# A change to a kernel

A Trainium2 kernel in raw Bass. Each change is traced through the code before it is run; then its result is given, and at the end why.

## The inputs

From the reference program:

~~~python
D_MODEL = 1024
BATCH = 1
SEQ = 512
DEPTH = 2
CTX_LEN = 256
GRID_W = 64
N_EVEN = (DEPTH + 1) // 2
N_ODD = DEPTH // 2
N_MOD = 6
EPS = 1e-6
MIX_WIDTH = D_MODEL
FOURIER_WIDTH = MIX_WIDTH // 2
FOURIER_GROUPS = 4
FOURIER_GROUP_DIM = FOURIER_WIDTH // FOURIER_GROUPS
GLA_HEADS = 4
GLA_VAL_WIDTH = MIX_WIDTH - FOURIER_WIDTH
GLA_DV = GLA_VAL_WIDTH // GLA_HEADS
GLA_DK = GLA_DV // 2
GLA_KEY_WIDTH = GLA_HEADS * GLA_DK
GLA_GATE_RANK = 16
GLA_GATE_TEMP = 16.0
GLA_CHUNK = 64
EVEN_SPLITS = [FOURIER_WIDTH,
               FOURIER_WIDTH + GLA_KEY_WIDTH,
               FOURIER_WIDTH + 2 * GLA_KEY_WIDTH,
               FOURIER_WIDTH + 2 * GLA_KEY_WIDTH + GLA_VAL_WIDTH,
               FOURIER_WIDTH + 2 * GLA_KEY_WIDTH + 2 * GLA_VAL_WIDTH]
EVEN_IN_WIDTH = EVEN_SPLITS[-1] + GLA_GATE_RANK
HEAD_DIM = 128
ATT_HEADS = D_MODEL // HEAD_DIM
ATT_KV_HEADS = 2
ATT_GROUP = ATT_HEADS // ATT_KV_HEADS
Q_WIDTH = ATT_HEADS * HEAD_DIM
Q_BLOCK = 128
CONV_W = 3
def setup_inputs(seed=0):
    out = dict(first_inputs(seed))
    for name, value in second_inputs(seed + 1).items():
        if name != "x":
            out[name + "_2"] = value
    return out
def setup_inputs(seed=0):
    import zlib
    import numpy as np
    out = dict(_drawn_inputs(seed))
    spreads = {}
    factors = {'g_gla_out': 2.735,
     'g_q': 7.678,
     'g_k': 8.0,
     'rw_lnx_g_2': 3.693,
     'rw_lnx_b_2': 5.011,
     'hg_lb_logits_2': 2.741,
     'hg_norm_g_2': 3.788}
    for name, (base, spread) in spreads.items():
        noise = np.random.default_rng([zlib.crc32(name.encode()), seed]).standard_normal(out[name].shape)
        drawn = base * np.exp(spread * noise) if base else spread * noise
        out[name] = jnp.asarray(drawn.astype(out[name].dtype))
    for name, factor in factors.items():
        out[name] = (out[name] * factor).astype(out[name].dtype)
    return out
~~~

## The kernel

This version passes the check below. Parts that the changes do not touch are left out, as marked.

~~~python
from contextlib import ExitStack
from math import exp
import concourse.bass as bass
from concourse import mybir
F32 = mybir.dt.float32
I32 = mybir.dt.int32
ALU = mybir.AluOpType
ACT = mybir.ActivationFunctionType
AX = mybir.AxisListType
MUL, ADD, SUB = ALU.mult, ALU.add, ALU.subtract
P = 128
D = 1024
KD = D // P
LAT, CTX = 512, 256
T = LAT + CTX
# ... lines 16 to 19 left out
KF = DFF // P
EPS = 1e-6
TAU = exp(-0.5)
GN_EPS = 1e-5 * 64
NE = 64
# ... lines 25 to 32 left out
COL = {}
_at = 0
for _name, _n in COLS:
    COL[_name] = _at
    _at += _n
NCOL = _at
OFF = {}
# ... lines 40 to 43 left out
    OFF[_name] = _at
    _at += _n
BIG = _at
BIG_N = 25600
STAT_N = 5500
STAT = BIG + BIG_N
ARENA = STAT + STAT_N
def stage(nc, name, names, early=None):
    st = ExitStack()
    sems = {n: nc.alloc_semaphore(f"{name}_{n}") for n in names.split()}
    sems.update(early or {})
    st.callback(nc.all_engine_barrier)
    st.callback(lambda: nc.clear_and_free_semaphores(list(sems.values())))
    return st, sems
class Count:
    def __init__(self, eng, sem, base=0):
        self.eng, self.sem, self.base, self.n = eng, sem, base, 0
    def done(self, ins):
        ins.then_inc(self.sem, 1)
        self.n += 1
        return ins
# ... lines 65 to 69 left out
def kernel_program(nc, io):
    top = ExitStack()
    with top:
        ar = top.enter_context(nc.sbuf_tensor("arena", [P, ARENA], F32))
        ps = top.enter_context(nc.psum_tensor("psum", [P, 8, 512], F32))
        def at(off, *dims):
            n = 1
            for d in dims:
                n *= d
            v = ar[:, off:off + n]
            if len(dims) == 2:
                v = v.rearrange("p (a b) -> p a b", a=dims[0])
            if len(dims) == 3:
                v = v.rearrange("p (a b c) -> p a b c", a=dims[0], b=dims[1])
            return v
# ... lines 85 to 114 left out
        project(nc, m, "ato", ato, m["A"], [LAT] * KD, residual(m, LAT, 1, 2), squares=LAT, then=up)
        down = Feed(nc, "dn1", io["w_ffn_down"][1], KF)
        ffn_up(nc, m, 1, LAT, up, Norm(m, LAT, 3, (1, 3)), down, Mods(m, io, [6, 7, 8], spare, [6, 7]))
# ... lines 118 to 127 stand in the diff
        rwkv_out(nc, m, io, hgp)
        hgrn_in(nc, m, hgp, Norm(m, T, 4, (2, 0), kept=True))
# ... lines 130 to 132 left out
        early = {n: nc.alloc_semaphore("rou_" + n) for n in ("w", "wsg", "wsd")}
        project(nc, m, "out", out, m["A"], [LAT] * KD, residual(m, LAT, 2, 2), squares=LAT,
                also=lambda sp: router_tables(sp, m, io, early))
# ... lines 136 to 142 stand in the diff
    def __init__(self, m, io, passes, slots, banks):
        self.m, self.passes, self.slots, self.banks = m, passes, slots, banks
        self.w = io["w_mod_r"]
        self.R, self.N = len(slots), KD * len(passes)
        self.SEMS = " mdm mdr mdt mde mdg " + " ".join(f"mdw{u}" for u in range(self.R)) + " "
        self.rows_at = m["at"](OFF["rows"], 512)
        self.pick = m["ident"].rearrange("p (j c) -> p j c", j=4)[:, :, 0:2]
# ... lines 150 to 180 left out
    def add(self, dve, s, u):
        m, n = self.m, self.passes[u]
        l, t = n // MOD_PASSES, n % MOD_PASSES
        cols, mod = m["cols"], m["mod"]
# ... lines 185 to 195 left out
                dve.scalar_tensor_tensor(m["gsc"][:, 2 * l + t // 2, v * KD:(v + 1) * KD], mod[:, l, v, k * KD:(k + 1) * KD],
                                         1.0, cols[:, g:g + KD], ADD, MUL).then_inc(s["mdg"], 1)
# ... lines 198 to 204 left out
def first_modulations(nc, m, io, then):
    mods = Mods(m, io, [0], [BIG + u * MOD_PASS for u in range(KD)], [0])
    st, s = stage(nc, "mod", "const x id zero sc own sq ss" + mods.SEMS)
    cols, X = m["cols"], m["X"]
    silu_c = m["at"](OFF["silu"], 2, KD, 32)
    ss, sq = m["at"](NRM_SS, T), m["at"](NRM_SQ, 2, T)
    with st, nc.Block() as block:
        @block.sync
        def _(sp):
            sp.dma_start(cols, io["cols"]).then_inc(s["const"], 16)
            mods.begin(sp, s)
            then.begin(m, sp)
        @block.gpsimd
        def _(pool):
            pool.dma_start(X, io["xT"].rearrange("(k p) n -> p k n", p=P)).then_inc(s["x"], 16)
            for name in ("ident", "ones", "bones"):
                pool.dma_start(m[name], io[name]).then_inc(s["id"], 16)
            pool.wait_ge(s["x"], 16)
            pool.wait_ge(s["id"], 48)
        @block.scalar
        def _(act):
            act.wait_ge(s["const"], 16)
            act.wait_ge(s["zero"], 1)
            cv = cols[:, COL["c"]:COL["c"] + 4 * KD].rearrange("p (g v k) -> p g k v", g=2, v=2)
# ... lines 229 to 231 left out
            for k in range(KD):
                if k >= 3:
                    act.wait_ge(s["ss"], k - 2)
                act.activation(ss if k == 0 else sq[:, k % 2, :], X[:, k, :], ACT.Square).then_inc(s["sq"], 1)
            mods.rows(act, s, 0)
        @block.tensor
        def _(pe):
            pe.wait_ge(s["sc"], 1)
            for i in range(KD):
                mods.step(pe, s, i)
            pe.wait_ge(s["id"], 48)
            mods.turn(pe, s, 0)
        @block.vector
        def _(dve):
            dve.memset(silu_c, 0.0).then_inc(s["zero"], 1)
            own = Count(dve, s["own"])
            own.done(dve.memset(m["misc"][:, 0:1], EPS))
# ... lines 249 to 254 stand in the diff
                    dve.wait_ge(s["ss"], k - 1)
                dve.tensor_tensor(ss, ss, sq[:, k % 2, :], ADD).then_inc(s["ss"], 1)
            dve.wait_ge(s["const"], 16)
            mods.add(dve, s, 0)
NRM_SS = STAT
NRM_SQ = NRM_SS + T
NRM_XN = NRM_SQ + 2 * T
NRM_RT = NRM_XN + 2 * T
NRM_KEPT = OFF["silu"]
class Feed:
    def __init__(self, nc, name, w, kt, slots=None):
        self.w, self.kt, self.n = w, kt, w.shape[0]
        self.slots = slots or 2 * KF // kt
        self.sems = {f"w{u}": nc.alloc_semaphore(f"{name}_w{u}") for u in range(self.slots)}
# ... lines 269 to 276 left out
    def rest(self, m, e, mm, between=None):
# ... lines 278 to 287 left out
    def arrived(self, e, t):
        e.wait_ge(self.sems[f"w{t % self.slots}"], 16 * (t // self.slots + 1))
# ... lines 290 to 292 left out
    def behind(self, m, e, feed, mm):
        self.begun = self.slots
        for t in range(min(self.slots, self.n)):
            e.wait_ge(mm, feed.last_over(t * self.kt * P, (t + 1) * self.kt * P))
# ... lines 297 to 306 stand in the diff
    def act(self, act, s):
# ... lines 308 to 318 stand in the diff
        if not self.kept:
            dve.wait_ge(s["nrs"], 1)
        for k in range(KD):
# ... lines 322 to 327 stand in the diff
    if n == T:
        mm = pe.matmul(m["ps"][:, 7, 0:CTX], m["ones"], ss[:, LAT:T], start=True, stop=True)
    mm.then_inc(s["nbc"], 1)
def wide_roots(act, m, s, root, n):
    act.activation(m["misc"][:, 30:31], m["misc"][:, 3:4], ACT.Ln)
    act.wait_ge(s["nbc"], 1)
# ... lines 334 to 344 stand in the diff
            feed.rest(m, sp, s["mm"])
            if also is not None:
                also(sp)
            if then is not None:
                then.behind(m, sp, feed, s["mm"])
# ... lines 350 to 369 left out
        def _(act):
            if norm is not None:
                norm.act(act, s)
            for t in range(N):
                if engines[t] == "act":
                    act.wait_ge(s["mm"], t + 1)
                    evac(t)[1](act, s, t % 4).then_inc(s["act"], 1)
# ... lines 377 to 394 stand in the diff
                    evac(t)[1](dve, s, t % 4).then_inc(s["dve"], 1)
                if squares is not None and t >= 2:
# ... lines 397 to 402 stand in the diff
    def evac(t):
        return "act", lambda act, s, b: act.activation(dst[:, t, 0:sizes[t]], pair_banks(m["ps"], b, sizes[t]),
                                                       ACT.Silu if t in silu else ACT.Copy)
    return evac
def residual(m, n, layer, which):
    def evac(t):
# ... lines 409 to 412 left out
                ins = dve.scalar_tensor_tensor(x, m["ps"][:, 2 * b + j, 0:e - a], g, x, MUL, ADD)
# ... lines 414 to 416 left out
def ffn_up(nc, m, layer, n, feed, norm, then, mods):
    N = 2 * KF
    st, s = stage(nc, f"up{layer}", Norm.SEMS + "mm cv tp own sl hv" + mods.SEMS, feed.sems)
    ps, A, cols, at = m["ps"], m["A"], m["cols"], m["at"]
    H = at(BIG, KF, T)
    cv = at(BIG + KF * T, 4, T)
# ... lines 423 to 427 left out
    with st, nc.Block() as block:
        @block.sync
        def _(sp):
            mods.begin(sp, s)
            feed.rest(m, sp, s["mm"], lambda w: mods.between(sp, s, 2, w))
            then.behind(m, sp, feed, s["mm"])
# ... lines 434 to 458 left out
        def _(act):
            norm.act(act, s)
            for t in range(N):
# ... lines 462 to 464 left out
                act.activation(cv[:, t % 4, 0:n], pair_banks(ps, t % 3, n), ACT.Identity, scale=column(t, 1),
                               bias=column(t, None)).then_inc(s["cv"], 1)
# ... lines 467 to 474 left out
        def _(dve):
            norm.dve(dve, s)
            own = Count(dve, s["own"])
            for t in range(N):
# ... lines 479 to 488 left out
                if t % 4 == 3:
                    dve.wait_ge(s["tp"], t + 1)
                    for q in (t // 2 - 1, t // 2):
                        dve.wait_ge(s["sl"], q + 1)
                        h = H[:, q, 0:n]
                        dve.tensor_tensor(h, h, cv[:, (2 * q + 1) % 4, 0:n], MUL).then_inc(s["hv"], 1)
# ... lines 495 to 497 left out
def norm_only(nc, m, name, norm):
    st, s = stage(nc, name, Norm.SEMS)
    with st, nc.Block() as block:
        @block.tensor
        def _(pe):
            norm.pe(pe, s)
        @block.scalar
        def _(act):
            norm.act(act, s)
# ... lines 507 to 565 stand in the diff
EV_Q = BIG + 4 * T
EV_K = BIG + 6 * T
EV_R = BIG + 8 * T
EV_V = BIG + 12 * T
# ... lines 570 to 585 left out
    at, W = m["at"], OFF["W"]
    return {"cos_lat": at(W, 4, LAT), "sin_lat": at(W + 4 * LAT, 4, LAT), "cos_ctx": at(W + 8 * LAT, 2, CTX),
            "sin_ctx": at(W + 8 * LAT + 2 * CTX, 2, CTX)}
def even_in(nc, m, io, feed, norm, early, mods):
    st, s = stage(nc, "evi", "rst " + Norm.SEMS + "wg mm act ab gm ex ln ls cu mid ep en vt vtc own g gp" + mods.SEMS, {**feed.sems})
    ps, at, cols = m["ps"], m["at"], m["cols"]
# ... lines 592 to 596 left out
    released, tiles = {}, {}
# ... lines 598 to 602 left out
    def bias(n):
# ... lines 604 to 606 left out
    with st, nc.Block() as block:
# ... lines 608 to 626 left out
        def _(pe):
            norm.pe(pe, s)
            for j, job in enumerate(EV_JOBS):
# ... lines 630 to 641 left out
                if kind == "vt":
                    p, half = i // 2, i % 2
# ... lines 644 to 668 left out
        def _(act):
            def logs():
# ... lines 671 to 694 left out
                act.wait_ge(s["mm"], tiles[kind, i] + 1)
# ... lines 696 to 749 left out
    st, s = stage(nc, "fft", "g gc o oc", early)
    at, ps, A = m["at"], m["ps"], m["A"]
# ... lines 752 to 786 left out
        def _(act):
            for g in range(4):
                act.wait_ge(s["g"], g + 1)
                if g >= 2:
                    act.wait_ge(s["o"], g - 1)
                act.activation(G[:, g % 2, :, :].rearrange("p t c -> p (t c)"),
                               ps[:, 3 * (g % 2):3 * (g % 2) + 3, :].rearrange("p a c -> p (a c)"), ACT.Copy).then_inc(s["gc"], 1)
        @block.vector
        def _(dve):
            for g in range(4):
                dve.wait_ge(s["o"], g + 1)
                dve.tensor_copy(A[:, g, :], pair_banks(ps, 3, T)).then_inc(s["oc"], 1)
# ... lines 799 to 806 left out
def gla_scan(nc, m, then):
    st, s = stage(nc, "gls", "sc sm tr trc up o oa ov zt z init sq")
    at, ps = m["at"], m["ps"]
    C = RW_C
    o = GL_SCRATCH
    S, o = [at(o + u * 2 * C, 2, C) for u in range(2)], o + 4 * C
# ... lines 813 to 816 left out
    masks = at(RW_MASKS, 2, 6, C)
    O, vt = at(GL_O, RW_NC, 2, P), at(EV_VT, 2, RW_NC, P)
    squares, ss = at(EV_U, RW_NC, 2, P), at(GL_SS, RW_NC, 2)
    ident = m["ident"]
    N = 2 * RW_NC
    H = [slice(0, 64), slice(64, 128)]
    item = [(j % 2, SCAN_ORDER[j % 2][j // 2]) for j in range(N)]
    first = [c not in [x for _, x in item[0:j]] for j, (_, c) in enumerate(item)]
# ... lines 825 to 845 left out
        def _(sp):
            then.begin(m, sp)
# ... lines 848 to 932 left out
GL_SS = NRM_XN
GL_ROOT = GL_SS + 24
def gla_out(nc, m):
    st, s = stage(nc, "glo", "rt rs x tr")
    at, ps = m["at"], m["ps"]
    C = RW_C
    O = at(GL_O, RW_NC, 2, P)
    ss, root, rstd = at(GL_SS, 2 * RW_NC), at(GL_ROOT, 2 * RW_NC), at(GL_ROOT + 2 * RW_NC, RW_NC, 2)
# ... lines 941 to 944 left out
        def _(pe):
            for n, (c0, p) in enumerate(groups):
                for e in range(4):
                    pe.wait_ge(s["x"], 4 * n + e + 1)
                    mm = pe.transpose(ps[:, n, e * P:(e + 1) * P], O[:, c0 + e, p, :], m["ident"])
                mm.then_inc(s["tr"], 1)
        @block.scalar
        def _(act):
            act.activation(root, ss, ACT.Sqrt, scale=1.0 / P, bias=m["misc"][:, 0:1]).then_inc(s["rt"], 1)
            act.wait_ge(s["rs"], 1)
            for c0, p in groups:
                for c in range(c0, c0 + 4):
                    act.activation(O[:, c, p, :], O[:, c, p, :], ACT.Identity, scale=rstd[:, c, p:p + 1]).then_inc(s["x"], 1)
# ... lines 958 to 988 left out
    st, s = stage(nc, "qkv", Norm.SEMS + "tab mm sq sm krt kr rope fin wide kn vc vt vo qrt own", feed.sems)
    ps, at, cols = m["ps"], m["at"], m["cols"]
    dst = at(BIG, 12, T)
    cos, sin = at(QK_COS, LAT), at(QK_SIN, LAT)
    sq, t1 = at(QK_SQ, 2, T), at(QK_T1, 2, LAT)
# ... lines 994 to 996 left out
    scale = float(P) ** -0.5
# ... lines 998 to 1005 left out
        def _(sp):
            sp.dma_start(cos, io["rope_cos"]).then_inc(s["tab"], 16)
            sp.dma_start(sin, io["rope_sin"]).then_inc(s["tab"], 16)
            feed.rest(m, sp, s["mm"])
# ... lines 1010 to 1116 left out
    st, s = stage(nc, "att", "sco mx nm ex rs pn tr ptc pv oe")
    at, ps = m["at"], m["ps"]
# ... lines 1119 to 1125 left out
    N = 32
    with st, nc.Block() as block:
        @block.sync
        def _(sp):
            then.begin(m, sp)
# ... lines 1131 to 1170 left out
            def done(n):
                act.wait_ge(s["pv"], 4 * n + 4)
                act.activation(m["A"][:, n, 0:LAT], ps[:, 6 + n % 2, :], ACT.Copy).then_inc(s["oe"], 1)
# ... lines 1174 to 1217 left out
RW_NC = T // RW_C
RW_Y = RW_KK
RW_SCRATCH = [(RW_R, 8 * T), (RW_WD, 2 * T), (RW_T1, T), (RW_Y + 4 * LAT, 4 * T - 4 * LAT)]
# ... lines 1221 to 1227 stand in the diff
    rs, sq = at(RW_A_HAT[0], 4, T), at(RW_R_HAT[0], 4, T)
    taps = [(dr, dc) for dr in (-1, 0, 1) for dc in (-1, 0, 1) if (dr, dc) != (0, 0)]
    tiles = [i for kind, i in RW_JOBS if kind != "s"]
    place = {("c", i): ("cv", j + 1) for j, i in enumerate(tiles[0:12])}
# ... lines 1232 to 1235 left out
    with st, nc.Block() as block:
        @block.sync
        def _(sp):
            feed.rest(m, sp, s["mm"])
            sp.wait_ge(s["nxn"], KD)
            loads(sp)
        @block.tensor
        def _(pe):
            norm.pe(pe, s)
            for j, job in enumerate(RW_JOBS):
                kind, i = job
# ... lines 1247 to 1252 stand in the diff
                    pe.wait_ge(s["sq"], i + 1)
                    pe.matmul(ps[:, 2 * b, :], m["bones"], sq[:, i, 0:LAT], start=True, stop=True)
                    pe.matmul(ps[:, 2 * b + 1, 0:CTX], m["bones"], sq[:, i, LAT:T], start=True, stop=True).then_inc(s["sum"], 1)
# ... lines 1256 to 1282 left out
                    act.wait_ge(s["mm"], tiles.index(i) + 1)
# ... lines 1284 to 1286 left out
        def _(dve):
            norm.dve(dve, s)
            own = Count(dve, s["own"])
            def conv(i, b):
# ... lines 1291 to 1307 left out
                own.link(dve.scalar_tensor_tensor(oo, x[:, 0:CTX - 1], col(0, -1), oo, MUL, ADD))
                oo = flat[:, i, LAT:T - 1]
                return dve.scalar_tensor_tensor(oo, x[:, 1:CTX], col(0, 1), oo, MUL, ADD)
            for j, (kind, i) in enumerate(RW_JOBS):
# ... lines 1312 to 1317 stand in the diff
                        dve.tensor_scalar(kk[:, i - 4, :], flat[:, i, :], cols[:, c:c + 1], None, MUL).then_inc(s["t"], 1)
                if kind == "s":
                    dve.wait_ge(s["sum"], i + 1)
                    dve.tensor_scalar(rs[:, i, :], pair_banks(ps, j % 4, T), 1e-24, None, ALU.max).then_inc(s["pw"], 1)
                if (kind, i) == ("c", 10):
                    for p in range(4):
                        dve.wait_ge(s["rt"], p + 1)
                        dve.tensor_tensor(kk[:, p, :], kk[:, p, :], rs[:, p, :], MUL)
def rwkv_gates(nc, m, io, early):
    st, s = stage(nc, "rwg", "pw pa sw sa cu ex t1 ka ea ep en own", early)
    at, ps, cols = m["at"], m["ps"], m["cols"]
# ... lines 1329 to 1333 left out
    N = 8
    def hat(which, n):
        return at(which[n % 2] + n // 2 * T, T)
    with st, nc.Block() as block:
        @block.tensor
        def _(pe):
            pe.wait_ge(s["gw"], 32)
            for n in range(N):
                d, p = n % 2, n // 2
                rows = slice(64 * d, 64 * d + 64)
                for w, x, b, made, taken in ((w2, wd, 0, "pw", "sw"), (a2, ad, 2, "pa", "sa")):
                    if n:
                        pe.wait_ge(s[taken], n)
                    lhsT = w[rows, p * P:(p + 1) * P]
                    pe.matmul(ps[:, b, :], lhsT, x[rows, 0:LAT], start=True, stop=True)
                    pe.matmul(ps[:, b + 1, 0:CTX], lhsT, x[rows, LAT:T], start=True, stop=True).then_inc(s[made], 1)
        @block.scalar
        def _(act):
            def gates(n):
# ... lines 1353 to 1421 left out
def load_rwkv_gates(sp, m, io, sems):
    w2, a2 = rwkv_gate_weights(m)
    sp.dma_start(w2, io["rw_w2_2"].rearrange("d r n -> (d r) n")).then_inc(sems["gw"], 16)
    sp.dma_start(a2, io["rw_a2_2"].rearrange("d r n -> (d r) n")).then_inc(sems["gw"], 16)
    sp.dma_start(m["at"](RW_EYE, RW_C), io["rw_eye"]).then_inc(sems["mk"], 16)
RW_MASKS = OFF["rw_masks"]
RW_EYE = RW_LAST + 2 * 4 * RW_NC
# ... lines 1429 to 1431 left out
def rwkv_scan(nc, m, io, early):
    st, s = stage(nc, "rws", RW_SEMS, early)
    at, ps = m["at"], m["ps"]
    regions = [list(x) for x in RW_SCRATCH]
    C = RW_C
# ... lines 1437 to 1458 left out
    masks, eye = at(RW_MASKS, 2, 3, 2 * C), at(RW_EYE, C)
    last = at(RW_LAST, 2, 4, RW_NC)
    Y = at(RW_Y, 4, LAT)
    ident = m["ident"]
    N = 2 * RW_NC
# ... lines 1464 to 1469 left out
        d, c, _ = item(j)
# ... lines 1471 to 1475 left out
    def bank(b, half=None):
# ... lines 1477 to 1479 left out
    def out(b, h, p, half=0):
# ... lines 1481 to 1691 left out
            def add(dst, b, other, half=0):
                return dve.tensor_tensor(dst, bank(b, half), other, ADD)
# ... lines 1694 to 1772 left out
    st, s = stage(nc, "rwo", "w mm1 mm2 mm3 yc sq lg rt t1 yn af fin own")
    at, ps, cols = m["at"], m["ps"], m["cols"]
    o = OFF["A"]
    g2 = at(o, 4 * P)
    sq, rs, t1 = (at(o + 4 * P + j * 2 * LAT, 2, LAT) for j in range(3))
    y, bon, v, gd, done = at(RW_Y, 4, LAT), at(RW_BON, 4, LAT), at(RW_V, 4, T), at(RW_GD, LAT), at(HG_Y, 4, LAT)
# ... lines 1779 to 1781 left out
        def _(sp):
            sp.dma_start(g2, io["rw_g2_2"]).then_inc(s["w"], 16)
            then.begin(m, sp, RW_PREFETCH)
# ... lines 1785 to 1868 left out
    st, s = stage(nc, "hgp", Norm.SEMS + "mm act d lb ln cu mid ep en own g", feed.sems)
    ps, at, cols = m["ps"], m["at"], m["cols"]
# ... lines 1871 to 1877 left out
    lg = cols[:, COL["lb"]:COL["lb"] + 16].rearrange("p (d e k) -> p e d k", d=2, e=2)
    sizes = [T] * 8 + [LAT] * 4 + [T] * 4 + [LAT] * 4
    N = len(sizes)
# ... lines 1881 to 1886 left out
        def _(sp):
            feed.rest(m, sp, s["mm"])
# ... lines 1889 to 1983 left out
def hgrn_scan(nc, m):
    st, s = stage(nc, "hgs", "sc sm tr trc up o oe zt z init y")
    at, ps = m["at"], m["ps"]
    C = RW_C
    W4 = 4 * C
    o = HG_SCRATCH
    S = [at(o + u * W4, 4, C) for u in range(2)]
# ... lines 1991 to 1994 left out
    masks = at(RW_MASKS, 2, 6, C)
    O, v = at(OFF["A"] + 4 * T, 4, T), at(HG_V, 4, T)
    ident = m["ident"]
    N = 2 * RW_NC
# ... lines 1999 to 2003 left out
        d, c, _ = item(j)
        return at(HG_K + (4 * d + p) * T + c * C, C)[H[h], :]
    def q_hat(j, p, h):
        d, c, _ = item(j)
# ... lines 2008 to 2010 left out
    def out(b, h, p, half=0):
# ... lines 2012 to 2019 left out
        def _(sp):
            sp.dma_start(m["A"][:, 0:4, 0:LAT], at(HG_Y, 4, LAT)).then_inc(s["y"], 16)
            sp.wait_ge(s["y"], 16)
# ... lines 2023 to 2061 left out
        def _(act):
            for j in range(N):
                act.wait_ge(s["tr"], j + 1)
                if j >= 2:
                    act.wait_ge(s["up"], j - 1)
                if j >= 10:
                    act.wait_ge(s["o"], j - 9)
                act.activation(kvT[j % 2].rearrange("p a b c -> p (a b c)"), ps[:, 2 + j % 2, :], ACT.Copy).then_inc(s["trc"], 1)
# ... lines 2070 to 2104 left out
    st, s = stage(nc, "hgo", "sq mm lg rt a")
    at, ps = m["at"], m["ps"]
    O, r = at(OFF["A"] + 4 * T, 4, T), at(HG_G, 4, LAT)
    sq, rs = at(HG_CUM, 4, LAT), at(HG_CUM + 4 * LAT, 4, LAT)
    gain = m["cols"][:, COL["hgn"]:COL["hgn"] + 1]
    with st, nc.Block() as block:
        @block.sync
        def _(sp):
            then.begin(m, sp)
        @block.scalar
        def _(act):
            for h in range(4):
                act.activation(sq[:, h, :], O[:, h, 0:LAT], ACT.Square).then_inc(s["sq"], 1)
            for h in range(4):
                act.wait_ge(s["mm"], h + 1)
                act.activation(rs[:, h, :], ps[:, h, :], ACT.Ln, scale=1.0 / 64, bias=m["misc"][:, 0:1]).then_inc(s["lg"], 1)
            for h in range(4):
                act.wait_ge(s["lg"], h + 1)
                act.activation(rs[:, h, :], rs[:, h, :], ACT.Exp, scale=-0.5).then_inc(s["rt"], 1)
        @block.tensor
        def _(pe):
            for h in range(4):
                pe.wait_ge(s["sq"], h + 1)
                pe.matmul(ps[:, h, :], m["bones"], sq[:, h, :], start=True, stop=True).then_inc(s["mm"], 1)
        @block.vector
        def _(dve):
            for h in range(4):
                x = O[:, h, 0:LAT]
                dve.wait_ge(s["rt"], h + 1)
                dve.scalar_tensor_tensor(x, x, gain, rs[:, h, :], MUL, MUL).then_inc(s["a"], 1)
                dve.wait_ge(s["a"], h + 1)
                dve.tensor_tensor(x, x, r[:, h, :], MUL)
# ... lines 2137 to 2150 left out
    at = m["at"]
# ... lines 2152 to 2159 left out
    st, s = stage(nc, "rou", "mm sg fo scc tu own gt tt tc row0 row1 pos cnt eb ebr z gu si up hd ht htc dn yc shy", early)
    at, ps, A = m["at"], m["ps"], m["A"]
    wgu, wdn = at(SH_W, KD, 2, 256), at(SH_W + 4096, 2, D)
    rw, rb, lower = at(RT_RW, KD, NE), at(RT_RB, NE), at(RT_LOWER, NE)
    before, qnum, iota = at(RT_BEFORE, P), at(RT_QNUM, 5, 2), at(RT_IOTA, P)
# ... lines 2165 to 2176 left out
    first, o = at(o, NE), o + NE
# ... lines 2178 to 2183 left out
    shift, o = at(o, 8), o + 8
# ... lines 2185 to 2196 left out
    one, o = at(o, NE), o + NE
# ... lines 2198 to 2219 left out
        def _(sp):
            for t in range(4):
                sp.wait_ge(s["tc"], t + 1)
                sp.dma_start(io["h2"][t * P:(t + 1) * P, :], rows[:, t % 2, :]).then_inc(s[f"row{t % 2}"], 16)
            for t in range(SH_EARLY):
                sp.wait_ge(s["yc"], 2 * t + 2)
                sp.dma_start(io["yshared"][t * P:(t + 1) * P, :], ys[t]).then_inc(s["shy"], 16)
            sp.wait_ge(s["row0"], 32)
            sp.wait_ge(s["row1"], 32)
            sp.wait_ge(s["shy"], 16 * SH_EARLY)
# ... lines 2230 to 2316 left out
        def _(pool):
            for t in range(SH_EARLY):
                pool.wait_ge(s["si"], t + 1)
                pool.wait_ge(s["up"], t + 1)
                if t:
                    pool.wait_ge(s["ht"], t)
                pool.tensor_tensor(hid, sg, su, MUL).then_inc(s["hd"], 1)
# ... lines 2324 to 2326 left out
            dve.tensor_tensor(fold, m["ident"][:, 0:NE], m["ident"][:, NE:2 * NE], ADD).then_inc(s["fo"], 1)
# ... lines 2328 to 2439 left out
            own.link(dve.tensor_copy(etab[0:1, 0:2 * P], ps[0:1, 6, 0:2 * P]))
def experts(nc, m, io):
# ... lines 2442 to 2448 stand in the diff
    wgu = [at(o + w * EW, KD, 2, 256) for w in range(NS)]
    wdn = [at(o + w * EW + 4096, 2, D) for w in range(NS)]
    o += NS * EW
    xg = [at(o + u * D, D) for u in range(NS)]
    o += NS * D
    xt = [at(o + u * KD * 64, KD, 64) for u in range(NS)]
    o += NS * KD * 64
    xs = at(o, KD, P)
# ... lines 2457 to 2464 stand in the diff
    ys = [at(o + u * D, D) for u in range(2)]
    o += 2 * D
# ... lines 2467 to 2475 left out
    half, o = at(o, NS), o + NS
# ... lines 2477 to 2480 left out
    ids, o = at(o, NS).bitcast(I32), o + NS
# ... lines 2482 to 2486 left out
    yrows = io["yrows"].rearrange("(r c) n -> r (c n)", c=16)
    def turns(e):
        return [e.value_load(etab[0:1, 4 * P + n:4 * P + n + 1], min_val=1, max_val=21) for n in range(3)]
    def over(e, sub, before=None):
# ... lines 2491 to 2516 left out
    with st, nc.Block() as block:
        @block.sync
        def _(sp):
            sp.sem_inc(s["use"], 3)
            sp.sem_inc(s["tr"], 3)
# ... lines 2522 to 2525 left out
            def load(w, q, uses):
                e = sp.value_load(etab[0:1, bass.ds(q, 1)], min_val=0, max_val=NE - 1)
                for j, n in enumerate("abc"):
                    sp.wait_ge(s["use" if n == "c" else "tr"], uses)
                    sp.dma_start(ring[w][:, j * 2048:(j + 1) * 2048].rearrange("p (a n) -> p a n", a=1),
                                 ew[j][:, bass.ds(e, 1), :]).then_inc(s[f"w{n}{w}"], 16)
            with sp.Fori(0, a) as i:
                for j, (v, uses) in enumerate(((0, 2), (2, 3), (3, 4), (4, 6), (6, 7), (7, 8), (8, 10), (10, 11), (11, 12))):
                    load(j % 3, i * 12 + v, i * 12 + uses)
# ... lines 2535 to 2551 stand in the diff
                if not isinstance(count, int) or count:
                    pool.wait_ge(s["pw"], count)
                pool.tensor_tensor(m["misc"][:, 31:32], m["misc"][:, 2:3], m["misc"][:, 2:3], ADD).then_inc(s["pw"], 1)
# ... lines 2555 to 2560 left out
            def sub(q, t, v, w, cnt, first):
                u = v % 3
                pool.wait_ge(s["tr"], q + 4)
                gather(u, q + 3, q * 2 + 3)
                pool.wait_ge(s["yc0"], q + (SH + 1))
# ... lines 2566 to 2587 left out
            pool.tensor_tensor(m["misc"][:, 30:31], m["misc"][:, 2:3], m["misc"][:, 2:3], ADD).then_inc(s["all"], 1)
        @block.tensor
        def _(pe):
# ... lines 2591 to 2614 left out
            def sub(q, t, v, w, cnt, first):
# ... lines 2616 to 2630 left out
                pe.wait_ge(s["hd"], q + (SH + 1))
                pe.wait_ge(s["htc"], q + SH)
                pe.transpose(ps[:, 1, 0:P], hid[:, 0:P], m["ident"]).then_inc(s["ht"], 1)
# ... lines 2634 to 2636 left out
                pe.wait_ge(s["htc"], q + (SH + 1))
                pe.wait_ge(s["yc0"], q + SH)
                for j in range(2):
                    for c in range(2):
                        mm = pe.matmul(ps[64 * c:64 * c + 64, 4, :], hT[:, j * 64:(j + 1) * 64],
                                       wdn[w][:, j, c * 512:(c + 1) * 512], start=(j == 0), stop=(j == 1))
# ... lines 2643 to 2657 stand in the diff
                act.activation(xt[u].rearrange("p k c -> p (k c)"), ps[:, 2, :], ACT.Copy).then_inc(s["trc"], 1)
            for n in range(SH):
# ... lines 2660 to 2667 left out
            act.wait_ge(s["tr"], 4)
# ... lines 2669 to 2687 left out
        def _(dve):
# ... lines 2689 to 2699 left out
            def index(u, c):
                dve.wait_ge(s["im"], c + 1)
                dve.tensor_scalar(gcol[:, u:u + 1], ps[:, 6, 3:4], 1.0, None, MUL)
                dve.tensor_scalar(half[:, u:u + 1], ps[:, 6, 4:5], 2.0, lane[:, 1:2], MUL, ADD)
                dve.tensor_scalar(valid, ps[:, 6, 1:2], -1.0, 1.0, MUL, ADD).then_inc(s["va"], 1)
                dve.wait_ge(s["va"], c * 2 + 1)
                dve.scalar_tensor_tensor(row[:, u:u + 1], valid, lane[:, 0:1], ps[:, 6, 0:1], MUL, ADD).then_inc(s["va"], 1)
                dve.wait_ge(s["va"], c * 2 + 2)
                dve.tensor_copy(idg[:, u:u + 1], row[:, u:u + 1]).then_inc(s["ix"], 1)
# ... lines 2709 to 2715 left out
            for n in range(SH):
                hidden(n, 1.0, 256)
                if n == SH - 1:
                    dve.wait_ge(s["use"], 4)
                else:
                    dve.wait_ge(s["dns"], 2 * n + 2)
                dve.tensor_copy(ys[n % 2][:, 512:D], ps[:, 5, :]).then_inc(s["yc1"], 1)
            def sub(q, t, v, w, cnt, first):
# ... lines 2724 to 2727 left out
                dve.tensor_scalar(ids[:, u:u + 1], row[:, u:u + 1], 16.0, half[:, u:u + 1], MUL, ADD).then_inc(s["ids"], 1)
                dve.wait_ge(s["ids"], q + 1)
                dve.wait_ge(s["hd"], q + (SH + 1))
                dve.wait_ge(s[f"ga{u}"], t * 16 + 16)
# ... lines 2732 to 2741 stand in the diff
                if k >= 2:
# ... lines 2743 to 2749 stand in the diff
                    squares(k - 1)
            squares(KD - 1)
# ... lines 2752 to 2789 left out
def kernel(**inputs):
# ... lines 2791 to 2796 left out
    def tiles(v):
        return v.reshape(v.shape[0] // P, P, v.shape[1] // P, P).transpose(2, 1, 0, 3).reshape(-1, P, v.shape[0])
    parts = {
# ... lines 2800 to 2807 left out
    cols = []
# ... lines 2809 to 2838 left out
    io = {k: nc.dram_tensor(k + "_in", v.shape, mybir.dt.from_np(v.dtype), kind="ExternalInput").ap()
          for k, v in arrays.items()}
    io["h2"] = nc.dram_tensor("h2", (LAT, D), F32, kind="Internal").ap()
    io["yrows"] = nc.dram_tensor("yrows", (LAT * 16, 512), F32, kind="Internal").ap()
    io["yshared"] = nc.dram_tensor("yshared", (LAT, D), F32, kind="Internal").ap()
# ... lines 2844 to 2847 left out
~~~

## The check

Each version is built for the chip and then run in the instruction-level simulator with its race detector on. The run must end, and the outputs must be finite and agree with the reference within bounds. A version can fail by a data race, a semaphore race, a deadlock, NaN or inf, wrong values, a read of memory that it has not written, or a refusal by the build. The simulator fills memory that was never written with NaN and refuses most reads of bytes that still belong to an earlier tile. The race detector takes semaphore waits and drains, with what follows from them, as order. Queue order serves between TensorE's matmuls and transposes, except in the row-tile case below; on another engine it does not order a compute instruction's write after an earlier compute instruction's read, whatever the distance. It also counts as data races, when nothing orders them, two engines on one PSUM bank and 32-partition quadrant, reads included; two matmuls from different row tiles of one tiling mode into one bank and quadrant; and two Pool instructions in which different Q7 cores both read or both write the same 16 partitions, the cores being counted from each operand's start partition. A wait on an engine's compute instruction covers its earlier compute instructions. Most reads of SBUF or PSUM bytes last written under another tensor's name are refused, padding included.

## Change 1, to the kernel above

~~~diff
--- before.py
+++ after.py
@@ -118,10 +118,9 @@
         rwp = Feed(nc, "rwp", io["w_in_2"][0:15], KD)
         ctx = {"ctx": nc.alloc_semaphore("ctx2")}
         project(nc, m, "dn1", down, H, [LAT] * KD, residual(m, LAT, 1, 5), squares=LAT, then=rwp,
-                also=lambda sp: load_ctx(sp, m, io, ctx))
-        final_norm(nc, m, "n4", COL["gfin"], ctx=ctx)
+                also=lambda sp: load_ctx(sp, m, io, ctx), gain=COL["gfin"], ctx=ctx)
         gates, masks = {"gw": nc.alloc_semaphore("rw_gw")}, {"mk": nc.alloc_semaphore("rw_mk")}
-        rwkv_in(nc, m, rwp, Norm(m, T, 4, (2, 0), keep=True), lambda sp: load_rwkv_gates(sp, m, io, {**gates, **masks}))
+        rwkv_in(nc, m, rwp, TwoNorms(m, 4, (2, 0), COL["gfin"]), lambda sp: load_rwkv_gates(sp, m, io, {**gates, **masks}))
         rwkv_gates(nc, m, io, gates)
         rwkv_scan(nc, m, io, masks)
         hgp = Feed(nc, "hgp", io["w_in_2"][15:35], KD)
@@ -136,7 +135,7 @@
         norm_only(nc, m, "n7", Norm(m, LAT, 5, (2, 3)))
         router(nc, m, io, early)
         experts(nc, m, io)
-        final_norm(nc, m, "n8", COL["gfin_2"], io=io)
+        final_norm(nc, m, "n8", COL["gfin_2"], io)
 MOD_PASS = 2048
 MOD_PASSES = MT * P // MOD_PASS
 class Mods:
@@ -249,6 +248,7 @@
             own.done(dve.memset(m["misc"][:, 1:2], GN_EPS))
             own.done(dve.memset(m["misc"][:, 2:3], 0.0))
             own.done(dve.memset(m["misc"][:, 3:4], 1.0))
+            own.done(dve.memset(m["misc"][:, 4:5], EPS * EPS))
             for k in range(1, KD):
                 dve.wait_ge(s["sq"], k + 1)
                 if k >= 2:
@@ -297,10 +297,10 @@
             self.load(m, e, t)
 class Norm:
     SEMS = "nlg nrs nbc nxn na "
-    def __init__(self, m, n, gsc, shift, keep=False, kept=False):
+    def __init__(self, m, n, gsc, shift, kept=False):
         self.m, self.n, self.gsc, self.shift, self.kept = m, n, gsc, shift, kept
         self.xn = m["at"](NRM_XN, 2, T)
-        self.root = m["at"](NRM_KEPT if keep or kept else NRM_SQ, T)[:, 0:n]
+        self.root = m["at"](NRM_KEPT if kept else NRM_SQ, T)[:, 0:n]
     def pe(self, pe, s):
         if not self.kept:
             wide_sums(pe, self.m, s, self.n)
@@ -308,11 +308,14 @@
         m = self.m
         if not self.kept:
             wide_roots(act, m, s, self.root, self.n)
+        self.modulate(act, s, m["gsc"][:, self.gsc, 0:KD])
+    def modulate(self, act, s, latent):
+        m = self.m
         for k in range(KD):
             act.wait_ge(s["nxn"], k + 1)
             for j, a, b in [(0, 0, LAT)] + ([(1, LAT, T)] if self.n == T else []):
                 o = act.activation(m["A"][:, k, a:b], self.xn[:, k % 2, a:b], ACT.Identity,
-                                   scale=m["gsc"][:, self.gsc, j * KD + k:j * KD + k + 1],
+                                   scale=m["gsc"][:, self.gsc, KD + k:KD + k + 1] if j else latent[:, k:k + 1],
                                    bias=m["mod"][:, self.shift[0], j, self.shift[1] * KD + k:self.shift[1] * KD + k + 1])
             o.then_inc(s["na"], 1)
     def dve(self, dve, s):
@@ -322,6 +325,42 @@
             if k >= 2:
                 dve.wait_ge(s["na"], k - 1)
             dve.tensor_tensor(self.xn[:, k % 2, 0:self.n], self.m["X"][:, k, 0:self.n], self.root, MUL).then_inc(s["nxn"], 1)
+class TwoNorms(Norm):
+    SEMS = "ngg ndl "
+    def __init__(self, m, gsc, shift, gain):
+        super().__init__(m, T, gsc, shift)
+        at = m["at"]
+        self.gain = m["cols"][:, gain:gain + KD]
+        self.logs, self.root, self.apart = at(BIG + 28 * T, T + LAT), at(BIG + 30 * T, T), at(BIG + 31 * T, LAT)
+        self.plain, self.first, self.both = at(NRM_RT, LAT), at(NRM_RT, LAT), m["misc"][:, 8:8 + KD]
+    def pe(self, pe, s):
+        wide_sums(pe, self.m, s, T)
+        pe.matmul(self.m["ps"][:, 5, :], self.m["ones"], self.plain, start=True, stop=True).then_inc(s["nbc"], 1)
+    def act(self, act, s):
+        m, ps, misc, logs = self.m, self.m["ps"], self.m["misc"], self.logs
+        act.activation(misc[:, 30:31], misc[:, 3:4], ACT.Ln)
+        act.wait_ge(s["nbc"], 1)
+        act.activation(logs[:, 0:LAT], ps[:, 6, :], ACT.Ln, scale=1.0 / D, bias=misc[:, 4:5])
+        act.activation(logs[:, LAT:T], ps[:, 7, 0:CTX], ACT.Ln, scale=1.0 / D, bias=misc[:, 0:1])
+        act.wait_ge(s["nbc"], 2)
+        act.activation(logs[:, T:T + LAT], ps[:, 5, :], ACT.Ln, scale=1.0 / D, bias=misc[:, 0:1]).then_inc(s["nlg"], 1)
+        act.wait_ge(s["nlg"], 1)
+        act.activation(self.root, logs[:, 0:T], ACT.Exp, scale=-0.5).then_inc(s["nrs"], 1)
+        act.activation(self.first, logs[:, T:T + LAT], ACT.Exp, scale=-0.5).then_inc(s["nrs"], 1)
+        act.wait_ge(s["ngg"], 1)
+        self.modulate(act, s, self.both)
+        kept = m["at"](NRM_KEPT, T)
+        act.activation(kept[:, LAT:T], logs[:, LAT:T], ACT.Exp, scale=-0.5)
+        act.wait_ge(s["ndl"], 1)
+        act.activation(kept[:, 0:LAT], self.apart, ACT.Exp, scale=-0.5)
+    def dve(self, dve, s):
+        dve.tensor_tensor(self.both, self.m["gsc"][:, self.gsc, 0:KD], self.gain, MUL).then_inc(s["ngg"], 1)
+        super().dve(dve, s)
+        dve.wait_ge(s["nrs"], 2)
+        dve.tensor_tensor(self.apart, self.logs[:, 0:LAT], self.logs[:, T:T + LAT], SUB).then_inc(s["ndl"], 1)
+    def own(self, dve, k):
+        x = self.m["X"][:, k, 0:LAT]
+        dve.scalar_tensor_tensor(x, x, self.gain[:, k:k + 1], self.first, MUL, MUL)
 def wide_sums(pe, m, s, n):
     ss = m["at"](NRM_SS, T)
     mm = pe.matmul(m["ps"][:, 6, :], m["ones"], ss[:, 0:LAT], start=True, stop=True)
@@ -334,11 +373,13 @@
     act.activation(root, pair_banks(m["ps"], 3, n), ACT.Ln, scale=1.0 / D, bias=m["misc"][:, 0:1]).then_inc(s["nlg"], 1)
     act.wait_ge(s["nlg"], 1)
     act.activation(root, root, ACT.Exp, scale=-0.5).then_inc(s["nrs"], 1)
-def project(nc, m, name, feed, src, sizes, evac, norm=None, squares=None, then=None, also=None):
-    st, s = stage(nc, name, Norm.SEMS + "mm act dve own sq ss", feed.sems)
+def project(nc, m, name, feed, src, sizes, evac, norm=None, squares=None, then=None, also=None, gain=None, ctx=None):
+    st, s = stage(nc, name, Norm.SEMS + "mm act dve own sq ss cx cs", {**feed.sems, **(ctx or {})})
     ps, kt, N = m["ps"], feed.kt, feed.n
     engines = [evac(t)[0] for t in range(N)]
     sq, ss = m["at"](NRM_SQ, 2, T), m["at"](NRM_SS, T)
+    kinds = [(ss, sq)] if gain is None else [(m["at"](NRM_RT, LAT), sq), (ss, m["at"](NRM_XN, 2, T))]
+    S = len(kinds)
     with st, nc.Block() as block:
         @block.sync
         def _(sp):
@@ -377,18 +418,36 @@
                 if squares is not None:
                     act.wait_ge(s["dve"], t + 1)
                     if t >= 3:
-                        act.wait_ge(s["ss"], t - 2)
-                    out = ss[:, 0:squares] if t == 0 else sq[:, t % 2, 0:squares]
-                    act.activation(out, m["X"][:, t, 0:squares], ACT.Square).then_inc(s["sq"], 1)
+                        act.wait_ge(s["ss"], S * (t - 2))
+                    for j, (total, one) in enumerate(kinds):
+                        out = total[:, 0:squares] if t == 0 else one[:, t % 2, 0:squares]
+                        scale = m["cols"][:, gain + t:gain + t + 1] if j else 1.0
+                        act.activation(out, m["X"][:, t, 0:squares], ACT.Square, scale=scale).then_inc(s["sq"], 1)
+        @block.gpsimd
+        def _(pool):
+            if ctx is not None:
+                pool.wait_ge(s["ctx"], 16)
+                X = m["X"]
+                c, q = ss[:, LAT:T], sq[:, 0, LAT:T]
+                pool.tensor_tensor(c, X[:, 0, LAT:T], X[:, 0, LAT:T], MUL).then_inc(s["cs"], 1)
+                for k in range(1, KD):
+                    if k > 1:
+                        pool.wait_ge(s["cs"], k)
+                    pool.tensor_tensor(q, X[:, k, LAT:T], X[:, k, LAT:T], MUL).then_inc(s["cx"], 1)
+                    pool.wait_ge(s["cx"], k)
+                    pool.wait_ge(s["cs"], k)
+                    pool.tensor_tensor(c, c, q, ADD).then_inc(s["cs"], 1)
         @block.vector
         def _(dve):
             if norm is not None:
                 norm.dve(dve, s)
             def add(t):
-                dve.wait_ge(s["sq"], t + 1)
-                if t >= 2:
-                    dve.wait_ge(s["ss"], t - 1)
-                dve.tensor_tensor(ss[:, 0:squares], ss[:, 0:squares], sq[:, t % 2, 0:squares], ADD).then_inc(s["ss"], 1)
+                for j, (total, one) in enumerate(kinds):
+                    dve.wait_ge(s["sq"], S * t + j + 1)
+                    if t >= 2:
+                        dve.wait_ge(s["ss"], S * (t - 2) + j + 1)
+                    out = total[:, 0:squares]
+                    dve.tensor_tensor(out, out, one[:, t % 2, 0:squares], ADD).then_inc(s["ss"], 1)
             for t in range(N):
                 if engines[t] == "dve":
                     dve.wait_ge(s["mm"], t + 1)
@@ -397,6 +456,9 @@
                     add(t - 1)
             if squares is not None:
                 add(N - 1)
+            if gain is not None:
+                dve.wait_ge(s["ss"], S * (N - 1))
+                dve.scalar_tensor_tensor(ss[:, 0:LAT], kinds[0][0], EPS, ss[:, 0:LAT], MUL, ADD)
 def pair_banks(ps, b, n):
     return ps[:, 2 * b:2 * b + 2, :].rearrange("p a c -> p (a c)")[:, 0:n]
 def copy_out(m, dst, sizes, silu=()):
@@ -507,59 +569,28 @@
         @block.vector
         def _(dve):
             norm.dve(dve, s)
-def final_norm(nc, m, name, gain, ctx=None, io=None):
-    st, s = stage(nc, name, "nlg nrs nbc x sq ss cx cs y", ctx)
-    X, at = m["X"], m["at"]
-    ss, sq, root = at(NRM_SS, T), at(NRM_SQ, 2, T), at(NRM_XN, LAT)
+def final_norm(nc, m, name, gain, io):
+    st, s = stage(nc, name, "nlg nrs nbc x y")
+    X, root = m["X"], m["at"](NRM_XN, LAT)
     with st, nc.Block() as block:
         @block.sync
         def _(sp):
-            if io is not None:
-                for k in range(KD):
-                    sp.wait_ge(s["x"], k + 1)
-                    sp.dma_start(io["out"][k * P:(k + 1) * P, :], X[:, k, 0:LAT]).then_inc(s["y"], 16)
-                sp.wait_ge(s["y"], 16 * KD)
+            for k in range(KD):
+                sp.wait_ge(s["x"], k + 1)
+                sp.dma_start(io["out"][k * P:(k + 1) * P, :], X[:, k, 0:LAT]).then_inc(s["y"], 16)
+            sp.wait_ge(s["y"], 16 * KD)
         @block.tensor
         def _(pe):
             wide_sums(pe, m, s, LAT)
         @block.scalar
         def _(act):
             wide_roots(act, m, s, root, LAT)
-            if ctx is not None:
-                for k in range(KD):
-                    act.wait_ge(s["x"], k + 1)
-                    if k >= 3:
-                        act.wait_ge(s["ss"], k - 2)
-                    out = ss[:, 0:LAT] if k == 0 else sq[:, k % 2, 0:LAT]
-                    act.activation(out, X[:, k, 0:LAT], ACT.Square).then_inc(s["sq"], 1)
-        @block.gpsimd
-        def _(pool):
-            if ctx is not None:
-                pool.wait_ge(s["ctx"], 16)
-                c, q = ss[:, LAT:T], sq[:, 0, LAT:T]
-                pool.tensor_tensor(c, X[:, 0, LAT:T], X[:, 0, LAT:T], MUL).then_inc(s["cs"], 1)
-                for k in range(1, KD):
-                    if k > 1:
-                        pool.wait_ge(s["cs"], k)
-                    pool.tensor_tensor(q, X[:, k, LAT:T], X[:, k, LAT:T], MUL).then_inc(s["cx"], 1)
-                    pool.wait_ge(s["cx"], k)
-                    pool.wait_ge(s["cs"], k)
-                    pool.tensor_tensor(c, c, q, ADD).then_inc(s["cs"], 1)
         @block.vector
         def _(dve):
             dve.wait_ge(s["nrs"], 1)
-            def add(k):
-                dve.wait_ge(s["sq"], k + 1)
-                if k >= 2:
-                    dve.wait_ge(s["ss"], k - 1)
-                dve.tensor_tensor(ss[:, 0:LAT], ss[:, 0:LAT], sq[:, k % 2, 0:LAT], ADD).then_inc(s["ss"], 1)
             for k in range(KD):
                 dve.scalar_tensor_tensor(X[:, k, 0:LAT], X[:, k, 0:LAT], m["cols"][:, gain + k:gain + k + 1], root,
                                          MUL, MUL).then_inc(s["x"], 1)
-                if ctx is not None and k >= 2:
-                    add(k - 1)
-            if ctx is not None:
-                add(KD - 1)
 def load_ctx(sp, m, io, sems):
     sp.dma_start(m["X"][:, :, LAT:T], io["ctx2T"].rearrange("(k p) n -> p k n", p=P)).then_inc(sems["ctx"], 16)
 EV_U = BIG
@@ -1221,7 +1252,7 @@
 RW_JOBS = [("c", 4), ("c", 5), ("c", 6), ("s", 0), ("c", 7), ("s", 1), ("c", 0), ("s", 2), ("c", 1), ("s", 3), ("c", 2), ("c", 3),
            ("c", 8), ("c", 9), ("c", 10), ("c", 11), ("x", 12), ("x", 13), ("x", 14)]
 def rwkv_in(nc, m, feed, norm, loads):
-    st, s = stage(nc, "rwp", Norm.SEMS + "mm cv own t sq sum pw lg rt act", feed.sems)
+    st, s = stage(nc, "rwp", Norm.SEMS + TwoNorms.SEMS + "mm cv own t sq sum pw lg rt act", feed.sems)
     ps, at, cols = m["ps"], m["at"], m["cols"]
     flat = at(BIG, 16, T)
     kk = at(RW_KK, 4, T)
@@ -1247,6 +1278,8 @@
                 b = j % 4
                 if j >= 4:
                     pe.wait_ge(s[place[RW_JOBS[j - 4]][0]], place[RW_JOBS[j - 4]][1])
+                if j == 2:
+                    pe.wait_ge(s["nlg"], 1)
                 if j == 3:
                     pe.wait_ge(s["nxn"], KD)
                 if kind == "s":
@@ -1312,6 +1345,8 @@
                 if kind == "c":
                     dve.wait_ge(s["mm"], tiles.index(i) + 1)
                     conv(i, j % 4).then_inc(s["cv"], 1)
+                    if 0 <= tiles.index(i) - 2 < KD:
+                        norm.own(dve, tiles.index(i) - 2)
                     if 4 <= i < 8:
                         dve.wait_ge(s["cv"], tiles.index(i) + 1)
                         c = COL["k_k"] + i - 4
@@ -2442,7 +2477,7 @@
     NS = 3
     SH = LAT // P - SH_EARLY
     st, s = stage(nc, "moe", "tab wa0 wa1 wa2 wb0 wb1 wb2 wc0 wc1 wc2 gu si hd ht htc dns use yc0 yc1 oh im ix own "
-                  "ga0 ga1 ga2 tr trc sc0 sc1 sc2 shy pw all va ids fs0 fs1 fs2 fs3 ft fx fd xz x sq ss " + " ".join(f"fl{n}" for n in range(8)))
+                  "ga0 ga1 ga2 tr trc sc0 sc1 sc2 shy pw all va ids fs0 fs1 fs2 fs3 ft fd xz x sq ss " + " ".join(f"fl{n}" for n in range(8)))
     at, ps, A, X = m["at"], m["ps"], m["A"], m["X"]
     o = BIG
     ring = [at(o + w * EW, EW) for w in range(NS)]
@@ -2457,8 +2492,8 @@
     o += D
     assert o <= STAT
     sq, sums = at(BIG, KD, LAT), at(NRM_SS, LAT)
-    rows_in = [at(BIG + t * 8 * D, 8, D) for t in range(3)] + [at(OFF["A"], 8, D)]
-    shared = [at(OFF["A"] + (8 + t) * D, D) for t in range(3)] + [at(BIG + 24 * D, D)]
+    rows_in = [at(BIG + t * 8 * D, 8, D) for t in range(3)] + [at(OFF["A"] + 4 * D, 8, D)]
+    shared = [at(OFF["A"] + t * D, D) for t in range(4)]
     o = OFF["W"]
     y = [at(o + u * 512, 512) for u in range(NS)]
     o += NS * 512
@@ -2535,17 +2570,18 @@
             with sp.Fori(0, b) as i:
                 for j, (v, uses) in enumerate(((0, 2), (2, 3), (3, 4), (5, 6), (6, 7), (8, 9))):
                     load(j % 3, a * 12 + i * 9 + v, a * 12 + i * 9 + uses)
+            sp.wait_ge(s["use"], 4)
+            sp.wait_ge(s["shy"], 16 * SH)
+            for t in range(4):
+                sp.dma_start(shared[t], io["yshared"][t * P:(t + 1) * P, :]).then_inc(s[f"fs{t}"], 16)
             with sp.Fori(0, c) as i:
                 for w in range(NS):
                     load(w, a * 12 + b * 9 + i * 3 + w, a * 12 + b * 9 + i * 3 + (w + 2))
             sp.wait_ge(s["all"], 1)
             for n in range(8):
-                t, h = n // 2, n % 2
-                half = slice(512 * h, 512 * h + 512)
-                sp.dma_start(rows_in[t][:, :, half],
-                             yrows[t * P:(t + 1) * P, :].rearrange("p (r n) -> p r n", r=8)[:, :, half]).then_inc(s[f"fl{n}"], 16)
-                if h == 0:
-                    sp.dma_start(shared[t], io["yshared"][t * P:(t + 1) * P, :]).then_inc(s[f"fs{t}"], 16)
+                t, four = n // 2, slice(4 * (n % 2), 4 * (n % 2) + 4)
+                sp.dma_start(rows_in[t][:, four, :],
+                             yrows[t * P:(t + 1) * P, :].rearrange("p (r n) -> p r n", r=8)[:, four, :]).then_inc(s[f"fl{n}"], 16)
         @block.gpsimd
         def _(pool):
             def take_waits(count):
@@ -2643,15 +2679,18 @@
                 mm.then_inc(s["use"], 1)
             over(pe, sub)
             for n in range(8):
-                t, h = n // 2, n % 2
+                t, second = n // 2, n % 2
                 pe.wait_ge(s["ft"], n + 1)
-                if h == 0:
+                if not second:
                     pe.wait_ge(s[f"fs{t}"], 16)
-                for k in range(4 * h, 4 * h + 4):
+                for k in range(KD):
                     c = slice(k * P, (k + 1) * P)
-                    for j, part in enumerate((rows_in[t][:, 0, c], rows_in[t][:, 1, c], shared[t][:, c])):
-                        mm = pe.matmul(ps[:, k, t * P:(t + 1) * P], part, m["ident"], start=(j == 0), stop=(j == 2))
-                mm.then_inc(s["fd"], 1)
+                    parts = [rows_in[t][:, 4 * second + j, c] for j in range(2)] + ([] if second else [shared[t][:, c]])
+                    for j, part in enumerate(parts):
+                        mm = pe.matmul(ps[:, k, t * P:(t + 1) * P], part, m["ident"], start=(n % 2 == 0 and j == 0),
+                                       stop=(n % 2 == 1 and j == 1))
+                    if n == 7:
+                        mm.then_inc(s["fd"], 1)
         @block.scalar
         def _(act):
             def rows(u):
@@ -2732,10 +2771,8 @@
                 index(u, q + 3)
             over(dve, sub)
             for n in range(8):
-                x = rows_in[n // 2][:, :, 512 * (n % 2):512 * (n % 2) + 512]
+                x = rows_in[n // 2][:, 4 * (n % 2):4 * (n % 2) + 4, :]
                 dve.wait_ge(s[f"fl{n}"], 16)
-                dve.tensor_tensor(x[:, 0:4, :], x[:, 0:4, :], x[:, 4:8, :], ADD).then_inc(s["fx"], 1)
-                dve.wait_ge(s["fx"], n + 1)
                 dve.tensor_tensor(x[:, 0:2, :], x[:, 0:2, :], x[:, 2:4, :], ADD).then_inc(s["ft"], 1)
             def squares(k):
                 dve.wait_ge(s["sq"], k + 1)
@@ -2743,7 +2780,7 @@
                     dve.wait_ge(s["ss"], k - 1)
                 dve.tensor_tensor(sums, sums, sq[:, k, :], ADD).then_inc(s["ss"], 1)
             for k in range(KD):
-                dve.wait_ge(s["fd"], 7 + k // 4)
+                dve.wait_ge(s["fd"], k + 1)
                 g = m["mod"][:, 2, 0, 5 * KD + k:5 * KD + k + 1]
                 dve.scalar_tensor_tensor(X[:, k, 0:LAT], ps[:, k, :], g, X[:, k, 0:LAT], MUL, ADD).then_inc(s["x"], 1)
                 if k >= 2:
~~~

### Trace

1. Hunks in order.
   - dn1's `project` takes `gain` and `ctx`, and the n4 `final_norm` goes. `rwkv_in` gets `TwoNorms`.
   - `misc[:, 4:5]` is set to EPS².
   - `Norm` loses `keep` and gains `modulate(latent)`.
   - `TwoNorms` is new: BIG+28T to 31T+LAT, NRM_RT, `misc` 8:16, PSUM bank 5, semaphores `ngg` and `ndl`.
   - `project` gets a second sum of squares in NRM_RT/NRM_SQ and NRM_SS/NRM_XN, with Pool context squares.
   - `rwkv_in` gets a wait on `nlg` at j=2 and `norm.own`.
   - `experts` moves `shared` and `rows_in[3]`, loads `shared` early, splits the rows 4+4, and changes the matmul accumulation and `fd`.

2. Does the algebra hold? The first root is r1 = (Sx/D+e)^-1/2. The second norm of g·x·r1 has r2 = (r1²·Sg/D+e)^-1/2, so r1·r2 = ((Sg+e·Sx)/D+e²)^-1/2. `project` ends with `ss = kinds[0][0]*EPS + ss`, where `kinds[0]` is the unscaled sum in NRM_RT and `kinds[1]` is the gain-scaled sum in `ss`. The latent log takes bias `misc[:, 4:5]` = e². The kept root is exp(-0.5(logA-logB)) = r2, as `apart` gives. `both` = gsc·gain serves the raw X. Context columns use bias `misc[:, 0:1]` and plain gsc, as they never had the first norm. The values agree.

3. The `project` counts, with S=2.
   - ACT at t=0 writes both totals (`sq` 1, 2). At t=1 it writes slot 1 and at t=2 slot 0, neither in use.
   - At t=3 it waits `ss` ≥ 2, which is add(1) complete for both kinds, freeing slot 1. At t=7 it waits 10, which is add(5) complete.
   - DVE add(1) waits `sq` 3, then 4. add(2), j=0 waits `ss` 1, the earlier write to the same total; j=1 waits 2. add(7), j=1 waits `sq` 16 and `ss` 12.
   - The closing instruction waits `ss` 14 = 2·7, the last increment.
   
   Each same-engine dependency has its wait.

4. Pool's part touches `ss[:, LAT:T]` and `sq[:, 0, LAT:T]`, while ACT and DVE stay in 0:LAT, so the bytes are disjoint. For k=2 it waits `cs` 2, so the add that read `q` is done before `q` is rewritten; the multiply is awaited through `cx`. The semaphore `ctx` joins this stage's dictionary, where `also` increments it, so its later clear is this stage's own. With `ctx` None the Pool body is empty. Each operand is SBUF, so Pool can access it.

5. NRM_RT+512 ends at word 4352 of STAT, below 5500. XN is idle in dn1, which passes no `norm`.

6. `TwoNorms` on PE and ACT. PE writes banks 6 and 7 and increments `nbc` to 1, then bank 5 from `plain`, giving `nbc` 2. ACT reads 6 and 7 after 1 and bank 5 after 2, so no bank is shared in time. `first` occupies the bytes of `plain`: could ACT overwrite it under PE? The write follows `act.wait_ge(s["nbc"], 2)`, which means that matmul is complete. `nlg` is attached to the last Ln and waited on before Exp, which covers all of `logs`.

7. Bank reuse by the projection: job j uses banks 2(j%4) and the next. Job 2 takes 4 and 5, so it writes bank 5, which an Ln reads. The line `if j == 2: pe.wait_ge(s["nlg"], 1)` holds it until that read is complete. Job 3 keeps its `nxn` wait for 6 and 7. ACT reaches `nlg` without the projection, so there is no cycle.

8. DVE and ACT cross-waits: DVE writes `both` (`ngg`), waits `nrs` 1, makes xn with the `na` waits, then waits `nrs` 2 and makes `apart` (`ndl`). ACT makes both roots before `ngg`, modulates, then awaits `ndl`. Neither waits on anything later than itself in the other's list. Both increments of `nrs` come from ACT in order.

9. `own` rewrites X in place, after xn read X on the same engine, and DVE queue order does not serve for that. Tile indices 2 to 9 give k=0 to 7, all of kind "c". Each follows `dve.wait_ge(s["mm"], tiles.index(i) + 1)`. That matmul consumed A, which ACT wrote after `nxn`; the matmul's wait on `na` is in left-out lines. If it is there as the use of A demands, the read is ordered before the write. `first` was awaited by `nrs` 2. The later kept norm multiplies this X by r2, as step 2 requires.

10. Do BIG+28T and beyond, or NRM_RT, collide with other data in `rwkv_in`? `flat` ends at 16T. The addresses of `kk`, `rs`, `sq` and the gate weights are left out. The largest new offset is 31T+512 = 24320, inside BIG_N. An overlap of BIG+28T and beyond with `rs` would still have order: ACT squares only after `norm.act`, and `rs` follows PE sums of those squares. The `sq`, `kk` and gate-weight addresses stay undecided, as does any other use of `misc` 4 and 8:16.

11. `experts` rows: n=0 loads rows 0:4 and DVE folds 2:4 into 0:2; n=1 does likewise for 4:8. PE adds slots 0, 1 and `shared` for n=0, then slots 4 and 5 for n=1: all eight rows once. In bank k, `start` comes only at n even, j=0, `stop` at n odd, j=1. The PSUM page of the Trainium skill says a first matmul clears the whole bank's bits. Here group t closes at n=2t+1 before group t+1 opens at 2t+2, so no open sum loses its bits.

12. `fd` rises only at n=7, once per k. DVE waits k+1 and reads bank k while PE is in later banks. Squares written to BIG overlay `rows_in[0]`, which PE had finished by then. The removed `fx` wait went with the removed add.

13. The early load of `shared` follows `use` ≥ 4 and `shy` ≥ 16·SH. The a and b loads wait on much larger `use` values, with trips at least 1, so shared-expert reads of A are past. All yshared stores are complete: the early ones were awaited in the router, the rest by `shy`. `shared` takes A+0..4096 and A is 8·768 = 6144 words, so it stays off W. The yshared store lines of `experts` are left out; no printed line makes them depend on the c loop.

14. `rows_in[3]` now ends at A+12288, against A+11264 before. It is written after `all`. What lies in those 1024 words depends on the left-out OFF table; a W of 6144 words after A would fit exactly, but no printed line states it.

15. No fault follows from printed lines. The riskiest new access is `first` over `plain` with bank 5 reuse, closed by `act.wait_ge(s["nbc"], 2)` and `pe.wait_ge(s["nlg"], 1)`. What remains is unseen addresses (steps 10 and 14), where a race or wrong values would come from. The forecast is a pass.

Verdict before the run: it passes the check (chance of passing: 73 in 100).

### Result

The version passed the check.

## Why change 1 passed

A near version deadlocked:

~~~text
DeadlockException: Deadlock detected!
simulate(): machine quiescent with 53 timeline(s) still parked — deadlock:
  core 0 I-22518: parked on SemWait { wait: SyncWait { sync_type: semaphore, id: 137, ant_name: Some("moe_fs0"), wait_mode: sem_ge_imm, wait_value: Some(16), wait_reg: None }, receive_overhead_ns: 29 }
  core 0 I-23145: parked on SemWait { wait: SyncWait { sync_type: semaphore, id: 143, ant_name: Some("moe_x"), wait_mode: sem_ge_imm, wait_value: Some(1), wait_reg: None }, receive_overhead_ns: 8 }
[cut]
~~~

From that version to this one:

~~~diff
--- before.py
+++ after.py
@@ -2571,4 +2571,8 @@
                 for j, (v, uses) in enumerate(((0, 2), (2, 3), (3, 4), (5, 6), (6, 7), (8, 9))):
                     load(j % 3, a * 12 + i * 9 + v, a * 12 + i * 9 + uses)
+            sp.wait_ge(s["use"], 4)
+            sp.wait_ge(s["shy"], 16 * SH)
+            for t in range(4):
+                sp.dma_start(shared[t], io["yshared"][t * P:(t + 1) * P, :]).then_inc(s[f"fs{t}"], 16)
             with sp.Fori(0, c) as i:
                 for w in range(NS):
~~~

The place most easily broken is the supply of `shared`. PE, at each even `n`, executes `pe.wait_ge(s[f"fs{t}"], 16)` before adding `shared[t]`. Change 1 removes the old increment, which stood in the final loop under `if h == 0:`. The only printed replacement is the loop of four DMAs before the `c` loop, each ending `.then_inc(s[f"fs{t}"], 16)`.

The near version lacks exactly this block, so nothing raises `moe_fs0`. The message shows I-22518 parked on `moe_fs0` at 16, which ties to PE's wait. PE then never reaches `mm.then_inc(s["fd"], 1)`. DVE, held on `fd`, never raises `x`, and I-23145 is parked on `moe_x` at 1 (likely ACT's squares, whose lines are left out). The deciding rule comes from the code and the message: a wait needs an instruction that raises its semaphore.

With the block present, each `fs{t}` gets 16 from one DMA, the full count that the Trainium skill's DMA page requires before data counts as landed. The block's own waits do not depend on the later loads: `use` at 4 needs one more than `sp.sem_inc(s["use"], 3)`, and `shy` counts earlier stores, whose lines are left out. The run ended, so both were met.

On a chip. No chip run of this version is shown, and a pass in the simulator leaves that open.

The trace in hindsight. The forecast was right. Step 13 came nearest, following the early load's guards, but no step counted `fs{t}` against PE's wait, which is where the near version stopped.

Step 13 holds in "The a and b loads wait on much larger `use` values": the first trip of the `a` loop begins at 2, 3, 4 but ends at 12, and one trip of `b` after it ends at 21. The early load stands after both loops, so with trips at least 1 its own `use` ≥ 4 is already met.

Its claim about reads of A, and steps 9, 10 and 14, rested on left-out lines or addresses. The pass shows that the check found no fault from them. Step 14 is wrong in what ended at A+11264 before: `rows_in[3]` ended at A+8192, and it was `shared[2]` that ended at A+11264.

To carry over. When a load is moved out of a loop together with its semaphore increment, find for every remaining wait the instructions that still raise it to the waited value, and check that their own waits do not depend on the waiter.
